# A change to a kernel

A Trainium2 kernel in Tile. Each change is traced through the code before it is run; then its result is given, and at the end why.

## The inputs

From the reference program:

~~~python
D_MODEL = 1024
BATCH = 1
SEQ = 512
DEPTH = 2
GRID_W = 64
CTX_LEN = 256
EPS = 1e-6
CONV_DIM = 512
CONV_WIDTH = 31
MLSTM_HEADS = 4
MLSTM_QK = 64
MLSTM_V = 128
MLSTM_CHUNK = 64
AB_SIZES = (CONV_DIM, CONV_DIM, MLSTM_HEADS * MLSTM_QK, MLSTM_HEADS * MLSTM_QK,
            MLSTM_HEADS * MLSTM_V, MLSTM_HEADS * MLSTM_V, 4 * MLSTM_HEADS)
AB_IN = sum(AB_SIZES)
AB_OUT = CONV_DIM + MLSTM_HEADS * MLSTM_V
MLA_HEADS = 16
MLA_Q_LORA = 512
MLA_KV_LORA = 256
MLA_NOPE = 64
MLA_ROPE = 32
MLA_V = 64
MLA_QK = MLA_NOPE + MLA_ROPE
MLA_IN = MLA_Q_LORA + MLA_KV_LORA + MLA_ROPE
ROPE_BASE = 10000.0
ATTN_BLOCK = 128
FFN_DIM = 2816
FFN_CONV_WIDTH = 3
DA_HEADS = 4
DA_HEAD_DIM = 64
DA_V_DIM = 2 * DA_HEAD_DIM
DA_QK = 2 * DA_HEADS * DA_HEAD_DIM
DA_WIDTH = DA_HEADS * DA_V_DIM
DIL_GROUPS = ((128, 1), (512, 4), (2048, 16))
DB_HEADS = 8
DB_HEAD_DIM = 64
DB_WIDTH = DB_HEADS * DB_HEAD_DIM
N_BRANCH = 2
FFN_HIDDEN = -(-8 * D_MODEL // (3 * 256)) * 256
Q_BLOCK = 128
def setup_inputs(seed=0):
    out = dict(first_inputs(seed))
    for name, value in second_inputs(seed + 1).items():
        if name != "x":
            out[name + "_2"] = value
    return out
def setup_inputs(seed=0):
    import zlib
    import numpy as np
    out = dict(_drawn_inputs(seed))
    spreads = {}
    factors = {'ab_ln_b': 4.162,
     'mla_q_norm': 8.0,
     'mla_q_gain': 8.0,
     'mla_k_gain': 8.0,
     'ffn_conv_b': 4.343}
    for name, (base, spread) in spreads.items():
        noise = np.random.default_rng([zlib.crc32(name.encode()), seed]).standard_normal(out[name].shape)
        drawn = base * np.exp(spread * noise) if base else spread * noise
        out[name] = jnp.asarray(drawn.astype(out[name].dtype))
    for name, factor in factors.items():
        out[name] = (out[name] * factor).astype(out[name].dtype)
    return out
~~~

## The kernel

This version passes the check below. Parts that the changes do not touch are left out, as marked.

~~~python
import math
from contextlib import ExitStack
import numpy as np
import concourse.bass as bass
import concourse.tile as tile
import concourse.bacc as bacc
from concourse import mybir
from concourse.bass_utils import run_bass_kernel_spmd
F32 = mybir.dt.float32
F32R = mybir.dt.float32r
AF = mybir.ActivationFunctionType
ALU = mybir.AluOpType
AX = mybir.AxisListType
PSUM = bass.MemoryType.PSUM
P = 128
D = 1024
KD = 8
T = 512
TC = 256
TA = T + TC
EPS = 1e-6
BIG = -1e30
FF = 2816
NF = 22
PARTS = (4, 4, 4, 4, 3, 3)
WC = 1024
GELU_C = 0.7978845608028654
CONVW = 31
SEQ_B = (1, 0, 5, 4, 3, 2)
_PAR = {}
# ... lines 31 to 42 left out
NPAR = _off
_CON = {}
# ... lines 45 to 51 left out
NCON = _off
def _consts():
    con = np.zeros((P, NCON), np.float32)
    def put(n, a):
        o, w = _CON[n]
        con[:, o : o + w] = a
# ... lines 58 to 78 left out
def _rope2():
    f32 = np.float32
    inv = (f32(1.0) / (f32(10000.0) ** (np.arange(0, 64, 2, dtype=f32) / f32(64)))).astype(f32)
    ang = np.arange(T, dtype=f32)[:, None] * inv[None, :]
    c, s = np.cos(ang).astype(f32).T, np.sin(ang).astype(f32).T
    cc = np.concatenate([c, c, c, c], 0)
    ss = np.concatenate([-s, s, -s, s], 0)
    return np.ascontiguousarray(np.stack([cc, ss], 1))
V0_STARTS = (0, 64, 192, 320, 384)
WIN = ((0, 1), (1, 2), (2, 3), (3, 4))
# ... lines 89 to 108 left out
def _chunks(w, kt, mc):
    k, m = w.shape
    a = w.reshape(k // (P * kt), kt, P, m // mc, mc)
    a = a.transpose(3, 0, 2, 1, 4)
    return np.ascontiguousarray(a).reshape(-1, P, kt * mc)
def _cols(v, n):
    return np.ascontiguousarray(np.asarray(v).reshape(n, P).T)
def host(inputs):
    g = {k: np.asarray(v) for k, v in inputs.items()}
    a = {}
    a["xT"] = np.ascontiguousarray(
        np.concatenate([g["ctx"][0], g["x"][0]], 0).T.reshape(KD, P, TA)
    )
    par = np.zeros((P, NPAR), np.float32)
    def put(n, v):
        o, w = _PAR[n]
        v = np.asarray(v)
        par[: v.shape[0], o : o + w] = v.reshape(v.shape[0], w)
# ... lines 127 to 206 left out
class Prog:
    def __init__(self, tc, I, dbg=None):
        self.tc, self.nc, self.I = tc, tc.nc, I
        self.dbg = dbg
        self.cnt = 0
    def par(self, n, lo=0, hi=None, rows=P):
        o, w = _PAR[n]
        return self.par_t[:rows, o + lo : o + (w if hi is None else hi)]
    def con(self, n):
        o, w = _CON[n]
        return self.con_t[:, o : o + w]
    def dump(self, name, aps):
        if self.dbg is None or name not in self.dbg:
            return
        for i, ap in enumerate(aps):
            self.nc.sync.dma_start(self.dbg[name][i], ap)
    def small(self, shape, name, dtype=F32):
        self.cnt += 1
        return self.sm.tile(shape, dtype, name=f"{name}_{self.cnt}", tag=name)
    def ps(self, tag="mm"):
        self.cnt += 1
        return self.psp.tile([P, 512], F32, name=f"ps_{tag}_{self.cnt}", tag=tag)
    def tl(self, pool, shape, tag, dtype=F32, bufs=None):
        self.cnt += 1
        return pool.tile(shape, dtype, name=f"{tag}_{self.cnt}", tag=tag, bufs=bufs)
    def raw(self, src, n=WC):
        t = self.tl(self.wp, [P, WC], "raw")
        self.nc.sync.dma_start(t[:, :n], src)
        return t
    def weights(self, src, n=WC):
        r = self.raw(src, n)
        h = self.tl(self.wp, [P, WC], "whi", F32R)
        l = self.tl(self.wp, [P, WC], "wlo", F32R)
        self.nc.scalar.copy(h[:, :n], r[:, :n])
        self.nc.vector.tensor_tensor(l[:, :n], r[:, :n], h[:, :n].bitcast(F32), ALU.subtract)
        return h, l
    def split(self, hi, lo, src, scale=None, bias=None):
        nc = self.nc
        if bias is not None:
            nc.scalar.activation(hi, src, AF.Identity, bias=bias)
            nc.vector.scalar_tensor_tensor(lo, src, bias, hi.bitcast(F32), ALU.add, ALU.subtract)
        elif scale is not None:
            nc.scalar.activation(hi, src, AF.Copy, scale=scale)
            nc.vector.scalar_tensor_tensor(lo, src, scale, hi.bitcast(F32), ALU.mult, ALU.subtract)
        else:
            nc.scalar.copy(hi, src)
            nc.vector.tensor_tensor(lo, src, hi.bitcast(F32), ALU.subtract)
    def mm3(self, out, a, b, first, last):
        mm = self.nc.tensor.matmul
        mm(out, a[0], b[0], start=first, stop=False)
        mm(out, a[0], b[1], start=False, stop=False)
        mm(out, a[1], b[0], start=False, stop=last)
    def fm(self, wts, rhs, segs, m=P, tag="mm"):
        mm = self.nc.tensor.matmul
        outs = [self.ps(tag) for _ in segs]
        n = len(wts)
        for k, (wh, wl, c) in enumerate(wts):
            xh, xl = rhs[k]
            for (w, x, f, s) in (
                (wh, xh, k == 0, False), (wh, xl, False, False), (wl, xh, False, k == n - 1)
            ):
                for o, (lo, hi) in zip(outs, segs):
                    mm(o[:m, : hi - lo], w[:, c : c + m], x[:, lo:hi], start=f, stop=s)
        return outs
    def tm(self, lhss, wts, n):
        mm = self.nc.tensor.matmul
        outs = [self.ps() for _ in lhss]
        for k, (wh, wl, c) in enumerate(wts):
            ws = slice(c, c + n)
            for o, lhs in zip(outs, lhss):
                ah, al = lhs[k]
                mm(o[:, :n], ah, wh[:, ws], start=(k == 0), stop=False)
                mm(o[:, :n], ah, wl[:, ws], start=False, stop=False)
                mm(o[:, :n], al, wh[:, ws], start=False, stop=(k == len(wts) - 1))
        return outs
    def rstd(self, blocks, dim, eps, name, src=None):
        nc = self.nc
        n = len(blocks)
        st = self.ps("st")
        for i, b in enumerate(blocks):
            nc.tensor.matmul(st[:, i : i + 1], b, self.ones[: b.shape[0], 0:1], start=True, stop=True)
        return self.rstd_of(st[:, :n], n, dim, eps, name)
    def rstd_of(self, ss, n, dim, eps, name):
        nc = self.nc
        v = self.small([P, n], "rv_" + name)
        nc.vector.tensor_scalar(v, ss, 1.0 / dim, eps, ALU.mult, ALU.add)
        r = self.small([P, n], "rs_" + name)
        nc.gpsimd.tensor_tensor(r, v, self.nhalf[:, :n], ALU.pow)
        return r
    def over(self, cols, out, mat="I"):
        for i, c in enumerate(cols):
            self.nc.tensor.matmul(
                out[:, i * P : (i + 1) * P], c.to_broadcast([P, P]), self.con(mat), start=True, stop=True
            )
        return out
    def squares(self, pool, tiles, n, tag="sq", acc_tag="sqacc"):
        nc = self.nc
        acc = self.tl(pool, [P, n], acc_tag)
        for k, x in enumerate(tiles):
            if k == 0:
                nc.scalar.activation(acc, x, AF.Square)
            else:
                s = self.tl(pool, [P, n], tag)
                nc.scalar.activation(s, x, AF.Square)
                nc.gpsimd.tensor_tensor(acc, acc, s, ALU.add)
        return acc
    def silu_c(self):
        nc = self.nc
        th = self.small([P, 16], "cth")
        cs = self.par_t[:, _PAR["c"][0] : _PAR["c"][0] + 16]
        nc.scalar.activation(th, cs, AF.Tanh, scale=0.5)
        s = self.small([P, 16], "csl")
        nc.vector.scalar_tensor_tensor(s, th, 1.0, cs, ALU.add, ALU.mult)
        nc.vector.memset(self.sc, 0.0)
        for i in range(2):
            nc.vector.tensor_scalar_mul(self.sc[:, :, i : i + 1], s[:, 8 * i : 8 * i + 8].unsqueeze(2), 0.5)
    def ada(self, layer, ch):
        nc = self.nc
        ps = self.ps("st")
# ... lines 326 to 336 left out
        mp = self.ps("st")
# ... lines 338 to 348 left out
    def m(self, layer, s, d, i):
        return self.mod[layer][:, 8 * s + d, i : i + 1]
    def modulated(self, pool, layer, s, x, hs, name, ctx=True):
# ... lines 352 to 356 left out
        Rl = self.ps("st")
# ... lines 358 to 360 left out
        if ctx:
            Rc = self.ps("st")
            self.over([r[:, i : i + 1] for i in range(2)], Rc)
            segs.append((0, TC, 1, Rc))
        for k in range(KD):
            t = self.tl(pool, [P, TA], "ht")
            for a, b, i, R in segs:
# ... lines 368 to 371 left out
    SEG = [(TC, TA), (0, TC)]
    def fmk(self, src, rhs, segs, n=KD):
        wh, wl = self.weights(src, n * P)
        return self.fm([(wh, wl, P * k) for k in range(n)], rhs, segs)
    def mixer0(self, x, hs):
        nc, tc, I = self.nc, self.tc, self.I
        SEG = self.SEG
        with tc.tile_pool(name="m0hm", bufs=1) as hmp:
            hm = [hmp.tile([P, TA], F32, name=f"hm{h}") for h in range(4)]
            with tc.tile_pool(name="m0a", bufs=1) as mp, tc.tile_pool(name="m0t", bufs=2) as tp:
                gh, gl = self.weights(I["ab_gt"][0], 128)
                G16 = self.tl(tp, [P, TA], "GB")[:16]
                og = self.fm([(gh, gl, 16 * k) for k in range(KD)], hs, SEG, m=16)
                for o, (a, b) in zip(og, SEG):
                    nc.scalar.activation(
                        G16[:, a:b], o[:16, : b - a], AF.Identity, bias=self.par("gate_bias", rows=16)
# ... lines 388 to 390 left out
                for i in range(4):
                    t = mp.tile([P, TA], F32, name=f"qk{i}")
                    for o, (a, b) in zip(self.fmk(I["ab_fm"][i], hs, SEG), SEG):
                        nc.scalar.activation(t[:, a:b], o[:, : b - a], AF.Copy, scale=1.0 if i < 2 else 0.125)
                    qk.append(t)
                wv = [self.weights(I["ab_v"][i]) for i in range(4)]
                os = self.tm(
                    [[(h[0][:, b * P : b * P + P], h[1][:, b * P : b * P + P]) for h in hs] for b in range(6)],
                    [(wv[k // 2][0], wv[k // 2][1], 512 * (k % 2)) for k in range(KD)], 512,
                )
                v1 = []
                for tb, o in enumerate(os):
                    t = mp.tile([P, 4, 129], F32, name=f"v1_{tb}")
# ... lines 404 to 408 left out
            with tc.tile_pool(name="m0b", bufs=1) as mp, tc.tile_pool(name="m0c", bufs=2) as tp:
                cw = mp.tile([P, 4 * CONVW], F32, name="cw")
# ... lines 411 to 415 left out
                for j in range(4):
                    th = self.tl(tp, [P, TA], "cth")
                    for o, (a, b) in zip(self.fmk(I["ab_fm"][12 + j], hs, SEG), SEG):
                        nc.scalar.activation(th[:, a:b], o[:, : b - a], AF.Tanh, scale=0.5)
                    nc.vector.scalar_tensor_tensor(th, th, 1.0, hm[j], ALU.add, ALU.mult)
                    hl = [mp.tile([P, TA], F32R, name=f"mx{j}{i}") for i in range(2)]
# ... lines 422 to 426 left out
                self.dump("mix", [t.bitcast(F32) for hl in mix for t in hl])
                for d in range(KD):
                    for o, (a, b), i in zip(self.fmk(I["ab_o"][d], mix, SEG), SEG, (0, 1)):
                        nc.vector.scalar_tensor_tensor(
                            x[d][:, a:b], o[:, : b - a], self.m(0, 2, d, i), x[d][:, a:b], ALU.mult, ALU.add
                        )
    def conv31(self, mp, tp, j, hs, cw):
        nc = self.nc
        SEG = self.SEG
        L = TA + 15
# ... lines 437 to 441 left out
        th = self.tl(tp, [P, TA], "cth")
        for (a, b), pa, pg, d in zip(SEG, oa, og, (30 + TC, 15)):
            nc.scalar.activation(th[:, a:b], pg[:, : b - a], AF.Tanh, scale=0.5)
            nc.vector.scalar_tensor_tensor(
                up[:, d : d + b - a], th[:, a:b], 1.0, pa[:, : b - a], ALU.add, ALU.mult
            )
        acc = mp.tile([P, L], F32, name=f"conv{j}")
# ... lines 449 to 464 left out
    def conv_norm(self, tp, accs, mix):
        nc = self.nc
        L = TA + 15
# ... lines 468 to 472 left out
        st = self.ps("st")
# ... lines 474 to 477 left out
        def both(cols):
            l, c = self.ps("st"), self.ps("st")
            self.over([cols[:, 2 + i : 3 + i] for i in range(4)], l)
            self.over([cols[:, i : i + 1] for i in range(2)], c)
            return ((TC, TA, TC + 15, l), (0, TC, 0, c))
        R = both(mu)
        q = self.tl(tp, [P, L], "up")
        nc.gpsimd.memset(q[:, TC : TC + 15], 0.0)
        for j in range(4):
            t = self.tl(tp, [P, L], "convt") if j else q
            for a, b, o, r in R:
                nc.vector.tensor_tensor(accs[j][:, o : o + b - a], accs[j][:, o : o + b - a], r[:, : b - a], ALU.subtract)
                nc.scalar.activation(t[:, o : o + b - a], accs[j][:, o : o + b - a], AF.Square)
                if j:
                    nc.gpsimd.tensor_tensor(q[:, o : o + b - a], q[:, o : o + b - a], t[:, o : o + b - a], ALU.add)
        rs = self.rstd([q[:, o : o + P] for o in offs], 512, EPS, "c6")
        R = both(rs)
        for j in range(4):
# ... lines 496 to 506 left out
    def gates0(self, mp, tp, G16):
        nc = self.nc
        pt = self.ps("st")
        for tb in range(6):
            nc.tensor.transpose(pt[:, 16 * tb : 16 * tb + 16], G16[:, tb * P : tb * P + P], self.con("I")[:16, :16])
        gt = mp.tile([P, 6, 2, 2, 4], F32, name="gt")
        nc.scalar.copy(gt.rearrange("p t d x h -> p (t d x h)"), pt[:, :96])
        f = mp.tile([P, 6, 2, 4], F32, name="g_f")
        z = mp.tile([P, 48], F32, name="g_z")
        e = mp.tile([P, 48], F32, name="g_e")
        z2 = mp.tile([P, 48], F32, name="g_z2")
        p = mp.tile([P, 48], F32, name="g_p")
# ... lines 519 to 532 left out
        LI = self.tl(tp, [P, TA], "S768", bufs=4)[:36]
        LF = self.tl(tp, [P, TA], "S768", bufs=4)[:36]
# ... lines 535 to 537 left out
                o = self.ps("st")
                for i in range((b - a) // P):
                    sb = s0 + i
                    nc.tensor.matmul(o[0:4, i * P : i * P + P], src(sb, 0), self.con("I"), start=True, stop=True)
# ... lines 542 to 549 left out
        F_ = self.tl(tp, [P, TA], "GB")[:36]
# ... lines 551 to 554 left out
        T3 = mp.tile([P, 3, 6, 36], F32, name="g_T3")
        for xi, src in enumerate((LI, LF, F_)):
            o = self.ps("st")
            for sb in range(6):
                nc.tensor.transpose(o[:, 36 * sb : 36 * sb + 36], src[:, sb * P : sb * P + P], self.con("I")[:36, :36])
            nc.scalar.copy(T3[:, xi].rearrange("p t c -> p (t c)"), o[:, :216])
        o = self.ps("st")
        ov = o[:, :72].rearrange("p (x t h) -> p x t h", x=3, t=6)
        nc.tensor.matmul(ov, self.con("J"), T3[:, :, :, 32:36], start=True, stop=True)
        TB = mp.tile([P, 3, 6, 4], F32, name="g_TB")
        nc.scalar.copy(TB.rearrange("p x t h -> p (x t h)"), o[:, :72])
        FLO = mp.tile([P, 6, 2, 4], F32, name="g_FLO")
# ... lines 567 to 569 left out
        def gcol(d, h, tb):
            return T3[:, 0, tb, h : h + 1] if d == 0 else TB[:, 0, SEQ_B[tb], h : h + 1]
        def Gcol(d, h, tb):
            return T3[:, 1, tb, h : h + 1] if d == 0 else T3[:, 1, SEQ_B[tb], 32 + h : 33 + h]
        return gcol, Gcol, FLO
    def mlstm(self, tp, q, k_, v1, gate, hm):
        nc = self.nc
        gcol, Gcol, FLO = gate
        for h in range(4):
            r0 = 64 * (h % 2)
            qh, kh = q[h // 2][r0 : r0 + 64], k_[h // 2][r0 : r0 + 64]
            S = {}
            GB = []
            for d in range(2):
                l, c = self.ps("st"), self.ps("st")
# ... lines 585 to 633 left out
            for ib in range(6):
# ... lines 635 to 637 left out
                for d in range(2):
# ... lines 639 to 643 left out
                    for n, j in enumerate(js):
                        s, va = S[d, j]
                        nc.tensor.matmul(
                            o[:, :129], s[:, ib * P - va : ib * P - va + P], v1[j][:, h, :],
                            start=(n == 0), stop=(n == len(js) - 1),
                        )
                    pn.append(o)
# ... lines 651 to 657 left out
                nc.scalar.activation(sq, hs[:, ib, :], AF.Square, accum_out=ss[:, ib : ib + 1])
            rs = self.rstd_of(ss, 6, 128, EPS, "l6")
            nc.vector.tensor_tensor(hs, hs, rs.unsqueeze(2).to_broadcast([P, 6, P]), ALU.mult)
            for a, b in ((0, TC), (TC, TA)):
                pt = self.ps("st")
                for i in range((b - a) // P):
                    nc.tensor.transpose(pt[:, i * P : i * P + P], hs[:, a // P + i, :], self.con("I"))
                nc.vector.tensor_scalar_mul(hm[h][:, a:b], pt[:, : b - a], self.par("head_gain", h, h + 1))
    def conv_ffn(self, layer, x, hs, ctx, out=None):
        nc, tc, I = self.nc, self.tc, self.I
        segs = self.SEG if ctx else self.SEG[:1]
        lo = 0 if ctx else TC
        W = TA - lo
        with tc.tile_pool(name=f"f{layer}", bufs=1) as fp:
            j0 = 0
            pend = None
            dn = 0
            for pi, kt in enumerate(PARTS):
                hid = []
                for j in range(j0, j0 + kt):
                    hid.append(self.ffn_pair(fp, layer, j, hs, segs, lo, W))
                j0 += kt
                if pend is not None:
                    self.ffn_down(layer, *pend, x, segs, lo, out)
                pend = (pi, hid, dn)
                dn += kt * P * D
                for ch in self.ada_todo[layer][pi]:
                    self.ada(*ch)
            self.ffn_down(layer, *pend, x, segs, lo, out)
    def ffn_pair(self, fp, layer, j, hs, segs, lo, W):
# ... lines 688 to 691 left out
        y = self.tl(fp, [P, W], "fy")
        for (a, b), o in zip(segs, og):
            a, b, n = a - lo, b - lo, b - a
            nc.scalar.activation(
# ... lines 696 to 703 left out
        nc.vector.scalar_tensor_tensor(t, t, 1.0, y, ALU.add, ALU.mult)
        for (a, b), o in zip(segs, ov):
            a, b, n = a - lo, b - lo, b - a
            nc.vector.scalar_tensor_tensor(t[:, a:b], t[:, a:b], 0.5, o[:, :n], ALU.mult, ALU.mult)
# ... lines 708 to 710 left out
    def ffn_down(self, layer, pi, hid, off, x, segs, lo, out):
        nc = self.nc
        kt = len(hid)
        n = kt * 256
        segs = [(a - lo, b - lo) for a, b in segs]
        for m2 in range(4):
            src = self.I[f"fdn{layer}"][off + m2 * P * n : off + (m2 + 1) * P * n].rearrange("(p c) -> p c", p=P)
            wh, wl = self.weights(src, n)
            for mi in range(2):
                d = 2 * m2 + mi
                os = self.fm([(wh, wl, 256 * k + P * mi) for k in range(kt)], hid, segs)
                for o, (a, b), i in zip(os, segs, (0, 1)):
                    xs = x[d][:, lo + a : lo + b]
                    dst = xs if out is None or pi < len(PARTS) - 1 else out[d]
                    nc.vector.scalar_tensor_tensor(dst, o[:, : b - a], self.m(layer, 5, d, i), xs, ALU.mult, ALU.add)
    def mixer1a(self, mp, hs):
        nc, tc, I = self.nc, self.tc, self.I
        SEG = self.SEG
        if True:
            cq = [[mp.tile([P, T], F32R, name=f"cq{k}{i}") for i in range(2)] for k in range(4)]
            ckv = [[mp.tile([P, TA], F32R, name=f"ckv{k}{i}") for i in range(2)] for k in range(2)]
            KR = mp.tile([P, 6, 32], F32, name="KR")
            krs = mp.tile([P, 6], F32, name="krs")
            with tc.tile_pool(name="m1t", bufs=2) as tp, self.psums(5, 3):
                acc = self.tl(tp, [P, TA], "sqa")
                for k in range(2):
                    s = acc if k == 0 else self.tl(tp, [P, TA], "sqt")
                    for o, (a, b) in zip(self.fmk(I["m_ckv"][k], hs, SEG), SEG):
                        self.split(ckv[k][0][:, a:b], ckv[k][1][:, a:b], o[:, : b - a], scale=self.par("kv_norm", k, k + 1))
                        nc.scalar.activation(s[:, a:b], o[:, : b - a], AF.Square)
# ... lines 741 to 743 left out
                kr = self.tl(tp, [32, TA], "kr")
                for o, (a, b) in zip(self.fm([(wh, wl, 32 * k) for k in range(KD)], hs, SEG, m=32), SEG):
                    nc.scalar.copy(kr[:, a:b], o[:32, : b - a])
                pt = self.ps("st")
                for tb in range(6):
                    nc.tensor.transpose(pt[:, 32 * tb : 32 * tb + 32], kr[:, tb * P : tb * P + P], self.con("I")[:32, :32])
# ... lines 750 to 755 left out
                for n in ("q", "k"):
                    tb_ = mp.tile([P, 4, 4, 16], F32, name=f"rt_{n}")
# ... lines 758 to 783 left out
    def mixer1b(self, x):
        nc, tc, I = self.nc, self.tc, self.I
        cq, ckv, KR, krs, rc, rq, tabs = self.lat
        if True:
            with tc.tile_pool(name="m1b", bufs=2) as tp, self.psums(2, 2, 2):
                for qd in range(4):
                    K, V = self.mla_kv(tp, qd, ckv, rc, KR, krs)
# ... lines 791 to 799 left out
    def mla_kv(self, tp, qd, ckv, rc, KR, krs):
# ... lines 801 to 803 left out
        for tb in range(6):
            sl = slice(tb * P, tb * P + P)
            (o,) = self.tm([[(c[0][:, sl], c[1][:, sl]) for c in ckv]], [(w[0], w[1], 512 * k) for k in range(2)], 512)
            v = self.tl(tp, [P, 256], "V", bufs=10)
            nc.scalar.activation(v, o[:, 256:512], AF.Copy, scale=rc[:, tb : tb + 1])
# ... lines 809 to 826 left out
    def mla_q(self, tp, qd, cq, rq, tab):
        nc = self.nc
        ws = [self.weights(self.I["m_uq"][qd * 2 + i], 768) for i in range(2)]
        Qs, scs = [], []
        for tb in range(4):
            sl = slice(tb * P, tb * P + P)
            (o,) = self.tm(
                [[(c[0][:, sl], c[1][:, sl]) for c in cq]],
                [(ws[k // 2][0], ws[k // 2][1], 384 * (k % 2)) for k in range(4)], 384,
            )
            q = self.tl(tp, [P, 4, 96], "Q", bufs=7)
# ... lines 838 to 855 left out
    def mla_pair(self, tp, K, V, Q, qs, h0):
# ... lines 857 to 862 left out
                pt = self.ps("st")
# ... lines 864 to 867 left out
            pt = self.ps("st")
# ... lines 869 to 874 left out
        for g in range(2):
            pTs = []
            for i, h in enumerate((h0, h0 + 1)):
                pT = self.tl(tp, [P, 6, 256], "pT", bufs=3)
                pTs.append(pT)
                for qi in range(2):
                    qb = 2 * g + qi
                    s = self.psp.two()
                    for c in range(2):
                        nc.tensor.matmul(
# ... lines 885 to 896 left out
                    )
                    rs = self.small([P, 1], "rsm")
                    nc.vector.reciprocal(rs, sm)
                    nc.vector.tensor_scalar_mul(p, p, rs)
                    for a, n in ((0, 4), (4, 2)):
                        pt = self.ps("st")
# ... lines 903 to 918 left out
        return hl
    def prenorm(self, tp, x, g, xg):
        nc = self.nc
        acc = self.tl(tp, [P, T], "nacc", bufs=1)
        for k in range(KD):
            self.split(xg[k][0], xg[k][1], x[k], scale=self.par(g, k, k + 1))
            if k == 0:
                nc.scalar.activation(acc, x[k], AF.Square)
            else:
                s = self.tl(tp, [P, T], "nsq")
                nc.scalar.activation(s, x[k], AF.Square)
                nc.gpsimd.tensor_tensor(acc, acc, s, ALU.add)
        return acc
    def postnorm(self, tp, x, y, acc, g):
        nc = self.nc
        r = self.rstd([acc[:, i * P : i * P + P] for i in range(4)], D, EPS, "x4")
        R = self.ps("st")
        self.over([r[:, i : i + 1] for i in range(4)], R)
        for k in range(KD):
            nc.vector.scalar_tensor_tensor(y[k], y[k], self.par(g, k, k + 1), R, ALU.mult, ALU.mult)
            nc.vector.tensor_tensor(x[k], x[k], y[k], ALU.add)
    def rope(self, tp, ps, tag, bufs):
        nc = self.nc
        raw = self.tl(tp, [P, T], "rraw")
# ... lines 943 to 952 left out
    def mixer2(self, l, x):
        nc, tc, I = self.nc, self.tc, self.I
        with ExitStack() as right:
            with tc.tile_pool(name=f"mxg{l}", bufs=1) as gp:
                xg = [[gp.tile([P, T], F32R, name=f"xg{k}{i}") for i in range(2)] for k in range(KD)]
                tab = gp.tile([P, 2, T], F32, name="rope2")
                nc.sync.dma_start(tab, I["rope2"])
                R = gp.tile([P, T], F32, name="R")
                with tc.tile_pool(name=f"mn{l}", bufs=2) as tp:
                    acc = self.prenorm(tp, x, f"mix_pre{l}", xg)
                    av = acc.rearrange("p (i b) -> p i b", b=4)
                    r = self.rstd(
                        [acc[:, i * P : i * P + P] for i in range(4)] + [av[:, :, b] for b in range(4)]
                        + [acc[:, s : s + P] for s in V0_STARTS], D, EPS, "x13",
                    )
                    Rp = self.ps("st")
                    self.over([r[:, i : i + 1] for i in range(4)], Rp)
                    nc.scalar.copy(R, Rp)
                with tc.tile_pool(name=f"mo{l}", bufs=1) as op:
                    of = [op.tile([P, T], F32, name=f"of{k}") for k in range(8)]
                    with tc.tile_pool(name=f"ma{l}", bufs=2) as ap:
                        nc.vector.tensor_tensor(tab, tab, R.unsqueeze(1).to_broadcast([P, 2, T]), ALU.mult)
                        self.CR, self.SR = tab[:, 0], tab[:, 1]
                        dm = ap.tile([P, 4, T], F32, name="dmask", bufs=1)
                        nc.sync.dma_start(dm, I["dmask"])
                        lam = self.lam(l)
                        va = self.values(ap, l, 0, xg, [slice(b * P, b * P + P) for b in range(4)], r, 0)
                        for h in range(4):
                            self.diff_head(ap, l, h, xg, va, lam, of[h])
                        cl = [slice(b, T, 4) for b in range(4)]
                        v0 = self.values(ap, l, 1, xg, [slice(s, s + P) for s in V0_STARTS], r, 8)
                        v1 = self.values(ap, l, 2, xg, cl, r, 4)
                        v2 = self.values(ap, l, 3, xg, cl, r, 4)
                        for hp in range(4):
                            self.dil_pair(ap, l, hp, xg, (v0, v1, v2), dm, of[4 + hp])
                    mp = right.enter_context(tc.tile_pool(name=f"mg{l}", bufs=1, side="right"))
                    mg = [[mp.tile([P, T], F32R, name=f"mg{k}{i}") for i in range(2)] for k in range(KD)]
                    with tc.tile_pool(name=f"mm{l}", bufs=1) as tp:
                        o2 = []
                        for k in range(8):
                            hl = [tp.tile([P, T], F32R, name=f"oh{k}{i}") for i in range(2)]
                            self.split(hl[0], hl[1], of[k])
                            o2.append(hl)
                        oa, ob = o2[:4], o2[4:]
                        self.merge(tp, l, xg, R, oa, ob, mg)
            with tc.tile_pool(name=f"my{l}", bufs=2) as tp:
                ys = [tp.tile([P, T], F32, name=f"y{k}", bufs=1) for k in range(KD)]
                acc = self.tl(tp, [P, T], "nacc", bufs=1)
                for d in range(KD):
                    (o,) = self.fmk(I[f"d_wo{l}"][d], mg, [(0, T)])
                    nc.scalar.copy(ys[d], o)
                    if d == 0:
                        nc.scalar.activation(acc, o, AF.Square)
                    else:
                        s = self.tl(tp, [P, T], "nsq")
                        nc.scalar.activation(s, o, AF.Square)
                        nc.gpsimd.tensor_tensor(acc, acc, s, ALU.add)
                self.postnorm(tp, x, ys, acc, f"mix_post{l}")
    def merge(self, tp, l, xg, R, oa, ob, mg):
        nc, I = self.nc, self.I
        for m2 in range(4):
            wa = self.weights(I[f"d_wa{l}"][m2])
            wb = self.weights(I[f"d_wb{l}"][m2])
            for mi in range(2):
                d = 2 * m2 + mi
                gts = []
                for w, o in ((wa, oa), (wb, ob)):
                    (q,) = self.fm([(w[0], w[1], 256 * k + P * mi) for k in range(4)], o, [(0, T)])
                    gts.append(q)
                for i in range(2):
                    (gq,) = self.fmk(I[f"d_gt{l}"][2 * d + i], xg, [(0, T)])
                    gt = self.tl(tp, [P, T], "gt", bufs=3)
                    nc.vector.tensor_tensor(gt, gq, R, ALU.mult)
                    nc.scalar.activation(gt, gt, AF.Tanh, scale=0.5)
                    nc.vector.scalar_tensor_tensor(gt, gt, 1.0, gts[i], ALU.add, ALU.mult)
                    gts[i] = gt
                nc.gpsimd.tensor_tensor(gts[0], gts[0], gts[1], ALU.add)
                self.split(mg[d][0], mg[d][1], gts[0], scale=0.5)
    def lam(self, l):
        nc = self.nc
        p = self.par(f"lam{l}").rearrange("p (a b c) -> p a b c", a=2, b=2)
        t = self.tl(self.sm, [P, 2, 64], "lmt", bufs=1)
        nc.vector.tensor_tensor(t, p[:, :, 0, :], p[:, :, 1, :], ALU.mult)
        s = self.small([P, 2], "lms")
        nc.vector.tensor_reduce(s, t, AX.X, ALU.add)
        nc.scalar.activation(s, s, AF.Exp)
        out = self.small([P, 1], "lam")
        init = 0.8 - 0.6 * math.exp(-0.3 * l)
        nc.vector.tensor_tensor(out, s[:, 1:2], s[:, 0:1], ALU.subtract)
        nc.vector.tensor_scalar_add(out, out, -init)
        return out
    def values(self, ap, l, vi, xg, sls, r, r0):
        nc = self.nc
        ws = [self.weights(self.I[f"d_v{l}"][4 * vi + i]) for i in range(4)]
        os = self.tm(
            [[(a[0][:, sl], a[1][:, sl]) for a in xg] for sl in sls],
            [(ws[k // 2][0], ws[k // 2][1], 512 * (k % 2)) for k in range(KD)], 512,
        )
        out = []
        for i, o in enumerate(os):
            v = self.tl(ap, [P, T], "v", bufs=13)
            if i % 2:
                nc.scalar.activation(v, o, AF.Copy, scale=r[:, r0 + i : r0 + i + 1])
            else:
                nc.vector.tensor_scalar_mul(v, o, r[:, r0 + i : r0 + i + 1])
            out.append(v)
        return out
    def diff_head(self, ap, l, h, xg, va, lam, of):
        nc = self.nc
        ident = self.con("I")
        qk = []
        for i in range(2):
            (o,) = self.fmk(self.I[f"d_qk{l}"][2 * h + i], xg, [(0, T)])
            qk.append(self.rope(ap, o, "qk", 9))
        q, k = qk
        aT = self.tl(ap, [P, 4, T], "pT")
        for qb in range(4):
            sm = self.small([P, 2], "dsm")
            ps_ = []
            for c in range(2):
                s = self.ps("st")
                nc.tensor.matmul(
                    s, q[64 * c : 64 * c + 64, qb * P : qb * P + P], k[64 * c : 64 * c + 64, :], start=True, stop=True
                )
                mx = self.small([P, 1], "mx")
                nc.vector.tensor_reduce(mx, s, AX.X, ALU.max)
                nc.vector.tensor_scalar_mul(mx, mx, -0.125)
                p = self.tl(ap, [P, T], "p", bufs=4)
                nc.scalar.activation(p, s, AF.Exp, bias=mx, scale=0.125, accum_out=sm[:, c : c + 1])
                ps_.append(p)
            rs = self.small([P, 2], "drs")
            nc.vector.reciprocal(rs, sm)
            nc.vector.tensor_tensor(rs[:, 1:2], rs[:, 1:2], lam, ALU.mult)
            nc.vector.tensor_scalar_mul(ps_[1], ps_[1], rs[:, 1:2])
            nc.vector.scalar_tensor_tensor(ps_[0], ps_[0], rs[:, 0:1], ps_[1], ALU.mult, ALU.add)
            pt = self.ps("st")
            for kb in range(4):
                nc.tensor.transpose(pt[:, kb * P : kb * P + P], ps_[0][:, kb * P : kb * P + P], ident)
            nc.scalar.copy(aT[:, :, qb * P : qb * P + P], pt.rearrange("p (k q) -> p k q", k=4))
        o = self.ps()
        for kb in range(4):
            nc.tensor.matmul(o, va[kb][:, h * P : h * P + P], aT[:, kb, :], start=(kb == 0), stop=(kb == 3))
        ot = self.tl(ap, [P, T], "p", bufs=4)
        nc.scalar.activation(ot, o, AF.Copy, scale=self.par(f"subln{l}"))
        sq = self.tl(ap, [P, T], "p", bufs=4)
        nc.scalar.activation(sq, o, AF.Square)
        r = self.rstd([sq[:, i * P : i * P + P] for i in range(4)], P, 1e-5, "x4")
        R = self.ps("st")
        self.over([r[:, i : i + 1] for i in range(4)], R)
        init = 0.8 - 0.6 * math.exp(-0.3 * l)
        nc.vector.scalar_tensor_tensor(of, ot, 1.0 - init, R, ALU.mult, ALU.mult)
    def dil_pair(self, ap, l, hp, xg, vs, dm, of):
        nc = self.nc
        ident = self.con("I")
        t = []
        for i in range(6):
            (o,) = self.fmk(self.I[f"l_qk{l}"][6 * hp + i], xg, [(0, T)])
            t.append(self.rope(ap, o, "qk", 9))
        pTs = []
        for c in range(2):
            r0 = 64 * c
            pT = self.tl(ap, [P, 4, 4, P], "pT")
            pTs.append(pT)
            cv = [a[r0 : r0 + 64].rearrange("p (i b) -> p i b", b=4) for a in t]
            for b in range(4):
                s = self.ps("st")
                k0 = t[1][r0 : r0 + 64]
                for w in range(4):
                    a0, a1 = (V0_STARTS[i] for i in WIN[w])
                    lhs = cv[0][:, 32 * w : 32 * w + 32, b]
                    so = s[32 * w : 32 * w + 32]
                    if a1 - a0 == P:
                        nc.tensor.matmul(so[:, :256], lhs, k0[:, a0 : a0 + 256], start=True, stop=True)
                    else:
                        nc.tensor.matmul(so[:, :P], lhs, k0[:, a0 : a0 + P], start=True, stop=True)
                        nc.tensor.matmul(so[:, P:256], lhs, k0[:, a1 : a1 + P], start=True, stop=True)
                for g in (1, 2):
                    nc.tensor.matmul(
                        s[:, P + P * g : 2 * P + P * g], cv[2 * g][:, :, b], cv[2 * g + 1][:, :, b], start=True, stop=True
                    )
                p = self.tl(ap, [P, T], "p", bufs=4)
                mx = self.small([P, 1], "mx")
                nc.vector.tensor_tensor_reduce(p, s, dm[:, b], 1.0, -3e38, ALU.add, ALU.max, mx)
                nc.vector.tensor_scalar_mul(mx, mx, -0.125)
                sm = self.small([P, 1], "sm")
                nc.scalar.activation(p, p, AF.Exp, bias=mx, scale=0.125, accum_out=sm)
                rs = self.small([P, 1], "rsm")
                nc.vector.reciprocal(rs, sm)
                nc.vector.tensor_scalar_mul(p, p, rs)
                pt = self.ps("st")
                for j in range(4):
                    nc.tensor.transpose(pt[:, j * P : j * P + P], p[:, j * P : j * P + P], ident)
                nc.scalar.copy(pT[:, :, b, :], pt.rearrange("p (k q) -> p k q", k=4))
        o = self.ps()
        nc.vector.memset(o, 0.0)
        ov = o.rearrange("p (b i) -> p b i", b=4)
        mm = nc.tensor.matmul
        hs = (2 * hp, 2 * hp + 1)
        for w in range(4):
            for half in range(2):
                for c, h in enumerate(hs):
                    mm(
                        ov[64 * c : 64 * c + 64, :, 32 * w : 32 * w + 32], vs[0][WIN[w][half]][:, 64 * h : 64 * h + 64],
                        pTs[c][:, half, :, 32 * w : 32 * w + 32], start=False, stop=False, skip_group_check=True,
                    )
        for b in range(4):
            for g in (1, 2):
                for c, h in enumerate(hs):
                    mm(
                        ov[64 * c : 64 * c + 64, b, :], vs[g][b][:, 64 * h : 64 * h + 64], pTs[c][:, g + 1, b, :],
                        start=False, stop=(g == 2), skip_group_check=True,
                    )
        nc.vector.tensor_copy(of.rearrange("p (i b) -> p b i", b=4), ov)
    def ffn2(self, l, x):
        nc, tc, I = self.nc, self.tc, self.I
        with tc.tile_pool(name=f"sf{l}", bufs=1) as fp, tc.tile_pool(name=f"st{l}", bufs=2) as tp:
            xg = [[fp.tile([P, T], F32R, name=f"fg{k}{i}") for i in range(2)] for k in range(KD)]
            acc = self.prenorm(tp, x, f"ffn_pre{l}", xg)
            r = self.rstd([acc[:, i * P : i * P + P] for i in range(4)], D, EPS, "x4")
            Rp = self.ps("st")
            self.over([r[:, i : i + 1] for i in range(4)], Rp)
            R = fp.tile([P, T], F32, name="fR")
            nc.scalar.copy(R, Rp)
            ys = [fp.tile([P, T], F32, name=f"fy{k}") for k in range(KD)]
            acc = self.tl(tp, [P, T], "nacc", bufs=1)
            def pair(j):
                (g,) = self.fmk(I[f"sup{l}"][2 * j], xg, [(0, T)])
                (u,) = self.fmk(I[f"sup{l}"][2 * j + 1], xg, [(0, T)])
                gs = self.tl(tp, [P, T], "gs")
                nc.vector.tensor_tensor(gs, g, R, ALU.mult)
                th = self.tl(tp, [P, T], "th")
                nc.scalar.activation(th, gs, AF.Tanh, scale=0.5)
                nc.vector.scalar_tensor_tensor(gs, th, 1.0, gs, ALU.add, ALU.mult)
                nc.vector.tensor_tensor(th, u, R, ALU.mult)
                nc.vector.scalar_tensor_tensor(gs, gs, 0.5, th, ALU.mult, ALU.mult)
                hl = [self.tl(tp, [P, T], "hid", F32R, bufs=16) for _ in range(2)]
                self.split(hl[0], hl[1], gs)
                return hl
            def down(pi, hid, off):
                kt = len(hid)
                n = kt * 256
                for m2 in range(4):
                    src = I[f"sdn{l}"][off + m2 * P * n : off + (m2 + 1) * P * n].rearrange("(p c) -> p c", p=P)
                    wh, wl = self.weights(src, n)
                    for mi in range(2):
                        d = 2 * m2 + mi
                        (o,) = self.fm([(wh, wl, 256 * k + P * mi) for k in range(kt)], hid, [(0, T)])
                        if pi == 0:
                            nc.scalar.copy(ys[d], o)
                            continue
                        nc.vector.tensor_tensor(ys[d], o, ys[d], ALU.add)
                        if pi == len(PARTS) - 1:
                            if d == 0:
                                nc.scalar.activation(acc, ys[d], AF.Square)
                            else:
                                s = self.tl(tp, [P, T], "nsq")
                                nc.scalar.activation(s, ys[d], AF.Square)
                                nc.gpsimd.tensor_tensor(acc, acc, s, ALU.add)
            j0 = dn = 0
            pend = None
            for pi, kt in enumerate(PARTS):
                hid = [pair(j) for j in range(j0, j0 + kt)]
                j0 += kt
                if pend is not None:
                    down(*pend)
                pend = (pi, hid, dn)
                dn += kt * P * D
            down(*pend)
            self.postnorm(tp, x, ys, acc, f"ffn_post{l}")
    def psums(self, mm, st, two=0):
        return Psums(self, mm, st, two)
    def run(self, out, stop=None):
        nc, tc, I = self.nc, self.tc, self.I
        self.NPOOL = 10
        self.stop = stop
        with (
            tc.tile_pool(name="cons", bufs=1) as cp,
            tc.tile_pool(name="small", bufs=4) as self.sm,
            tc.tile_pool(name="w", bufs=3) as self.wp,
        ):
            self.par_t = cp.tile([P, NPAR], F32, name="par")
            self.con_t = cp.tile([P, NCON], F32, name="con")
            nc.sync.dma_start(self.par_t, I["par"])
            nc.sync.dma_start(self.con_t, I["con"])
            self.ones = cp.tile([P, 1], F32, name="ones")
            nc.vector.memset(self.ones, 1.0)
            self.nhalf = cp.tile([P, 64], F32, name="nhalf")
            nc.vector.memset(self.nhalf, -0.5)
            self.sc = cp.tile([P, 8, 32], F32, name="sc")
            self.mod = [cp.tile([P, 48, 2], F32, name=f"mod{l}") for l in range(2)]
            self.silu_c()
            self.ada_todo = {0: [[(1, 2 * i), (1, 2 * i + 1)] for i in range(6)], 1: [[]] * 6}
            with ExitStack() as late:
                x2 = self.block1(late)
                if x2 is None:
                    return
                self.dump("x1f", x2)
                with self.psums(5, 3):
                    for l in range(2):
                        self.mixer2(l, x2)
                        self.dump(f"y{l}", x2)
                        self.ffn2(l, x2)
                        self.dump(f"y{l}f", x2)
                if out is not None:
                    for k in range(KD):
                        nc.sync.dma_start(out[k], x2[k])
    def block1(self, late):
        nc, tc, I = self.nc, self.tc, self.I
        with tc.tile_pool(name="x1", bufs=1) as xp:
            x = []
            for k in range(KD):
                t = xp.tile([P, TA], F32, name=f"x{k}")
                nc.sync.dma_start(t, I["xT"][k])
                x.append(t)
            def hs():
                return [[self.tl(self.hp, [P, TA], "h", F32R) for _ in range(2)] for _ in range(KD)]
            def norm(layer, s, ctx=True):
                h = hs()
                with tc.tile_pool(name=f"n{layer}{s}", bufs=2) as tp:
                    self.modulated(tp, layer, s, x, h, "", ctx)
                return h
            with tc.tile_pool(name="h1", bufs=16) as self.hp:
                with self.psums(6, 2):
                    for ch in range(4):
                        self.ada(0, ch)
                    h = norm(0, 0)
                    self.dump("h0", [t.bitcast(F32) for hl in h for t in hl])
                    self.mixer0(x, h)
                    self.dump("x0", x)
                    if self.stop == "x0":
                        return None
                    self.conv_ffn(0, x, norm(0, 3), True)
                    self.dump("x0f", x)
                    if self.stop == "x0f":
                        return None
                    h = norm(1, 0)
                m1 = ExitStack()
                self.mixer1a(m1.enter_context(tc.tile_pool(name="m1", bufs=1, side="right")), h)
            with m1:
                self.mixer1b(x)
                self.dump("x1", [t[:, TC:TA] for t in x])
                if self.stop == "x1":
                    return None
            with tc.tile_pool(name="h2", bufs=16) as self.hp:
                xp = late.enter_context(tc.tile_pool(name="x2", bufs=1, side="right"))
                x2 = [xp.tile([P, T], F32, name=f"xx{k}") for k in range(KD)]
                with self.psums(6, 2):
                    self.conv_ffn(1, x, norm(1, 3, False), False, x2)
        return x2
class Psums:
    def __init__(self, prog, mm, st, two):
        self.prog, self.n, self.cnt = prog, {"mm": mm, "st": st, "two": two}, 0
        self.pools = {}
    def __enter__(self):
        self.cms = []
        for k, n in self.n.items():
            if n:
                self.prog.cnt += 1
                cm = self.prog.tc.tile_pool(name=f"ps{k}{self.prog.cnt}", bufs=n, space=PSUM)
                self.pools[k] = cm.__enter__()
                self.cms.append(cm)
        self.before = getattr(self.prog, "psp", None)
        self.prog.psp = self
        return self
    def __exit__(self, *e):
        for cm in reversed(self.cms):
            cm.__exit__(*e)
        self.prog.psp = self.before
    def tile(self, shape, dt, name, tag):
        return self.pools[tag].tile(shape, dt, name=name, tag=tag)
    def two(self):
        self.prog.cnt += 1
        return self.pools["two"].tile([P, 2, 512], F32, name=f"two_{self.prog.cnt}", tag="two")
def kernel(**inputs):
    arrays = host(inputs)
    nc = bacc.Bacc("TRN2", target_bir_lowering=False, num_devices=1)
    ins = {k: nc.dram_tensor("in_" + k, list(v.shape), F32, kind="ExternalInput").ap() for k, v in arrays.items()}
    out = nc.dram_tensor("out_0_dram", [KD, P, T], F32, kind="ExternalOutput").ap()
    with tile.TileContext(nc) as tc:
        Prog(tc, ins).run(out)
    r = run_bass_kernel_spmd(nc, [{"in_" + k: v for k, v in arrays.items()}], core_ids=[0])
    y = np.asarray(r.results[0]["out_0_dram"]).reshape(D, T)
    return np.ascontiguousarray(y.T).reshape(1, T, D)
~~~

## The check

Each version is built for the chip and then run in the instruction-level simulator with its race detector on. The run must end, and the outputs must be finite and agree with the reference within bounds. A version can fail by a data race, a semaphore race, a deadlock, NaN or inf, wrong values, a read of memory that it has not written, or a refusal by the build. The simulator fills memory that was never written with NaN and refuses most reads of bytes that still belong to an earlier tile. Tile gives a tile its slot at its first write; tiles of one tag take their slots in the order in which the code first writes them, while other ready work may be reordered; a deadlock over slots is found when the kernel is built. The race detector takes semaphore waits and drains, with what follows from them, as order. Queue order serves between TensorE's matmuls and transposes, except in the row-tile case below; on another engine it does not order a compute instruction's write after an earlier compute instruction's read, whatever the distance. It also counts as data races, when nothing orders them, two engines on one PSUM bank and 32-partition quadrant, reads included; two matmuls from different row tiles of one tiling mode into one bank and quadrant; and two Pool instructions in which different Q7 cores both read or both write the same 16 partitions, the cores being counted from each operand's start partition. A wait on an engine's compute instruction covers its earlier compute instructions. Most reads of SBUF or PSUM bytes last written under another tensor's name are refused, padding included.

## Change 1, to the kernel above

~~~diff
--- before.py
+++ after.py
@@ -1044,10 +1044,12 @@
     def values(self, ap, l, vi, xg, sls, r, r0):
         nc = self.nc
         ws = [self.weights(self.I[f"d_v{l}"][4 * vi + i]) for i in range(4)]
-        os = self.tm(
-            [[(a[0][:, sl], a[1][:, sl]) for a in xg] for sl in sls],
-            [(ws[k // 2][0], ws[k // 2][1], 512 * (k % 2)) for k in range(KD)], 512,
-        )
+        os = []
+        for part in (sls[:3], sls[3:]) if len(sls) > 4 else (sls,):
+            os += self.tm(
+                [[(a[0][:, sl], a[1][:, sl]) for a in xg] for sl in part],
+                [(ws[k // 2][0], ws[k // 2][1], 512 * (k % 2)) for k in range(KD)], 512,
+            )
         out = []
         for i, o in enumerate(os):
             v = self.tl(ap, [P, T], "v", bufs=13)
@@ -1089,7 +1091,7 @@
             for kb in range(4):
                 nc.tensor.transpose(pt[:, kb * P : kb * P + P], ps_[0][:, kb * P : kb * P + P], ident)
             nc.scalar.copy(aT[:, :, qb * P : qb * P + P], pt.rearrange("p (k q) -> p k q", k=4))
-        o = self.ps()
+        o = self.ps("pv")
         for kb in range(4):
             nc.tensor.matmul(o, va[kb][:, h * P : h * P + P], aT[:, kb, :], start=(kb == 0), stop=(kb == 3))
         ot = self.tl(ap, [P, T], "p", bufs=4)
@@ -1143,7 +1145,7 @@
                 for j in range(4):
                     nc.tensor.transpose(pt[:, j * P : j * P + P], p[:, j * P : j * P + P], ident)
                 nc.scalar.copy(pT[:, :, b, :], pt.rearrange("p (k q) -> p k q", k=4))
-        o = self.ps()
+        o = self.ps("pv")
         nc.vector.memset(o, 0.0)
         ov = o.rearrange("p (b i) -> p b i", b=4)
         mm = nc.tensor.matmul
@@ -1219,8 +1221,8 @@
                 dn += kt * P * D
             down(*pend)
             self.postnorm(tp, x, ys, acc, f"ffn_post{l}")
-    def psums(self, mm, st, two=0):
-        return Psums(self, mm, st, two)
+    def psums(self, mm, st, two=0, pv=0):
+        return Psums(self, mm, st, two, pv)
     def run(self, out, stop=None):
         nc, tc, I = self.nc, self.tc, self.I
         self.NPOOL = 10
@@ -1247,7 +1249,7 @@
                 if x2 is None:
                     return
                 self.dump("x1f", x2)
-                with self.psums(5, 3):
+                with self.psums(4, 3, 0, 1):
                     for l in range(2):
                         self.mixer2(l, x2)
                         self.dump(f"y{l}", x2)
@@ -1300,8 +1302,8 @@
                     self.conv_ffn(1, x, norm(1, 3, False), False, x2)
         return x2
 class Psums:
-    def __init__(self, prog, mm, st, two):
-        self.prog, self.n, self.cnt = prog, {"mm": mm, "st": st, "two": two}, 0
+    def __init__(self, prog, mm, st, two, pv):
+        self.prog, self.n, self.cnt = prog, {"mm": mm, "st": st, "two": two, "pv": pv}, 0
         self.pools = {}
     def __enter__(self):
         self.cms = []
~~~

### Trace

1. The diff, hunk by hunk.
 - `values`: one `self.tm` call becomes two when `sls` has more than 4 entries (3 slices, then the rest). It touches "mm" PSUM tiles and the weight tags "raw", "whi", "wlo".
 - `diff_head`: the output `o` moves from tag "mm" to "pv".
 - `dil_pair`: the output `o` moves from tag "mm" to "pv".
 - `psums`: takes a fourth count, `pv=0`, and passes it on.
 - `run`: `self.psums(5, 3)` becomes `self.psums(4, 3, 0, 1)`.
 - `Psums.__init__`: takes `pv` and adds the key "pv" to `self.n`.

2. Bank budget. `[P, 512]` F32 is 2048 bytes per partition, one bank. The new call gives mm 4, st 3, two 0, pv 1, so 8 banks. The Trainium skill's PSUM page gives 8 banks of 2 KiB per partition, so it fits exactly. `if n:` skips "two". The other callers, `psums(6, 2)`, `psums(5, 3)` in `mixer1a` and `psums(2, 2, 2)`, get pv 0 and create no such pool.

3. Does anything ask for "pv" where no pool exists? `self.ps("pv")` appears in `diff_head` and `dil_pair` only. Both are called from `mixer2`, which runs inside `with self.psums(4, 3, 0, 1):`. `Psums.tile` looks up `self.pools[tag]`, and "pv" is there. The lookup works.

4. Does a single "pv" slot block? In `diff_head`, `o` is written by four matmuls, kb 0 to 3, and read by two ScalarE activations into `ot` and `sq`. After these it can be released, and nothing before the release needs another "pv" tile. The next head's first matmul waits for both reads. In `dil_pair`, `nc.vector.memset(o, 0.0)` is the first write, the matmuls follow, and `tensor_copy` to `of` is the last reader. The chain is straight.

5. Does the bank's history harm the `start=False` matmuls in `dil_pair`? The memset writes zeros over all 512 columns and 128 partitions of the tile. With a bit set, the matmul adds onto 0; with it clear, it overwrites, and later ones add. The skill's PSUM page names this idiom as sound on trn2. The slot's earlier user changes only the bits, so the sum is the same.

6. Do other users of "mm" live with 4 banks? `merge` holds two results `q` and then one `gq` at a time, so 3. `pair` in `ffn2` holds `g` and `u`, so 2. `down` holds 1, and `rope` receives one `o`. These fit.

7. `values` with 4 slices: `va`, `v1`, `v2`. `len(sls) > 4` is false, so `part` is the whole list. `tm` makes 4 tiles and the pool has 4 slots. The loop is k outermost, so w0 serves k = 0, 1, then w1, w2, w3. The weight pool is `tc.tile_pool(name="w", bufs=3)`, and `weights` passes no `bufs`, so "whi" and "wlo" have 3 slots each. w3 takes w0's slot after the k = 1 matmuls, the last readers of w0. The 4 accumulators are all progressing by then, so this call runs.

8. `values` with 5 slices: `v0`, `V0_STARTS = (0, 64, 192, 320, 384)`. `part` is `sls[:3]`, then `sls[3:]`: tiles o0, o1, o2, then o3, o4. The evacuation loop `for i, o in enumerate(os)` comes after both. That is 5 "mm" tiles over 4 slots. Is that alone fatal? o0's readers, `tensor_scalar_mul(v, o, ...)` on VectorE, depend only on o0's matmuls. Ready work may be ordered ahead of o4's first write, so o0 could be evacuated and its bank handed on. By bank count alone there is a way out, provided o0 can finish.

9. Can o0 finish? o0's last matmuls, k = 6 and 7, read `ws[3]`. `ws[3]`'s `h` needs a slot of tag "whi". The three slots hold w0, w1 and w2.

10. Who must read w0, w1, w2 before one is released? The first part reads w0 at k = 0, 1, w1 at k = 2, 3, and w2 at k = 4, 5. The second part is a fresh `tm` with the same `ws`, so it reads w0 again at its own k = 0, 1 for both o3 and o4, and likewise w1 and w2. A release depends on all accessors of the tile, so none of the three goes free before o4's matmuls on it.

11. Could the second part go first under reordering? o3 can take the fourth bank and run k = 0 to 5. o4's first matmul, `mm(o[:, :n], ah, wh[:, ws], start=(k == 0), ...)`, needs a fifth bank. Banks are held by o0, o1, o2, o3. The first three are released only after evacuation, which follows their k = 7 matmuls, which read w3. o3 also ends with w3. First writes within a tag keep code order, so o4 cannot take a bank before o0 to o2.

12. The circle closes: w3's first write waits for the release of w0, w1 or w2. Each of those waits for o4's matmuls, o4 waits for a bank from o0 to o3, and each of these needs w3. "wlo" has the same circle. Could a leftover from outside free a slot? Earlier users of "whi" and of "mm" only finish and give back, and with all of them gone the count is still 3 weights and 4 banks. Later tiles come after in order. Nothing breaks it.

13. The old code took 5 banks at once and shared one k sweep, so w0 was dead after k = 1. The split removes that sharing. The call is reached in layer 0 of `mixer2`, after the four `diff_head` calls.

14. Weighing. Left-out lines (`rope`, `mla_*` and others) are not needed for this circle. Steps 2 to 7 show no other fault. The slot circle in step 12 holds in every order the scheduler may choose and is met while the kernel is built, before any value is computed. The forecast is a deadlock over the "whi"/"wlo" and "mm" slots in the `v0` call.

Verdict before the run: it deadlocks (chance of passing: 3 in 100).

### Result

The version deadlocked.

~~~text
DeadlockException: Deadlock detected!
Tile raw_3152_16251 (needed by I-16252, InstDMACopy from kernel.py::234) is waiting for a slot of tag 'raw' of pool 'w' (bufs=3); all of that tag's slots are held by raw_3133_16098, raw_3146_16239, raw_3149_16245.
Tile whi_3134_16100 (needed by I-16102, InstTensorCopy from kernel.py::240) is waiting for a slot of tag 'whi' of pool 'w' (bufs=3); all of that tag's slots are held by whi_3125_16082, whi_3128_16088, whi_3131_16094.
Tile ps_mm_3140_16180 (needed by I-16184, InstMatmult from kernel.py::278) is waiting for a slot of tag 'mm' of pool 'psmm2854' (bufs=4); all of that tag's slots are held by ps_mm_3136_16104, ps_mm_3137_16105, ps_mm_3138_16106, ps_mm_3139_16179.
Tile ps_pv_3371_17430 (needed by I-17431, InstMemset from kernel.py::1149) is waiting for a slot of tag 'pv' of pool 'pspv2856' (bufs=1); all of that tag's slots are held by ps_pv_3278_16949.
If the tiles on a line above must be live at the same time, raise bufs= for their tag or give some of them another tag.
  line 1333, in kernel: with tile.TileContext(nc) as tc:
~~~

## Trying a fix

Step 12 found this. whi_3134 is w3, kept out by w0 to w2 (whi_3125, 3128, 3131); ps_mm_3140 is o4, kept out by o0 to o3 (ps_mm_3136 to 3139). The raw and pv lines follow from it. Each part needs its own weight tiles.

~~~diff
--- before.py
+++ after.py
@@ -1044,7 +1044,7 @@
     def values(self, ap, l, vi, xg, sls, r, r0):
         nc = self.nc
-        ws = [self.weights(self.I[f"d_v{l}"][4 * vi + i]) for i in range(4)]
         os = []
         for part in (sls[:3], sls[3:]) if len(sls) > 4 else (sls,):
+            ws = [self.weights(self.I[f"d_v{l}"][4 * vi + i]) for i in range(4)]
             os += self.tm(
                 [[(a[0][:, sl], a[1][:, sl]) for a in xg] for sl in part],
~~~

The first part's w0 is free after its k = 1 matmuls, so its w3 gets a slot and o0 to o2 finish without the second part. Their evacuations depend on nothing later, so o0's bank can go to o4. No pool grows and the sums are unchanged. The remaining risk is that the evacuations stand after o4's matmuls in code and must be scheduled ahead; the message's later pending tiles suggest that such work does proceed. Chance of passing: 92 in 100.

The patched version passed the check.

The run confirms that fresh weights for each part free the first `tm` from the second, and that evacuations standing after o4's matmuls can still hand on a bank; the patched version was not run on a chip. The patch cures the fault and keeps the split and the "pv" bank. It gives up the single load: the five-slice call now loads and splits its four weight chunks twice. The sentence "Each part needs its own weight tiles" is too strict: a fourth slot for each of "whi" and "wlo" would also let w3 in and open the circle, if SBUF has the room, which was not tried.

## Why change 1 failed

The deciding rule is that a slot goes free only after every reader of its tile, while first writes within a tag keep code order. The order of first writes is in the check's text, and the message shows w0 to w2 and o0 to o3 still holding their slots. Before the change, five banks and one k sweep served the `v0` call: each weight was dead after its two k steps, and w3 needed nothing from a later sweep.

On a chip. The build stops while the instructions are being ordered, so no program exists and nothing reaches a chip.

The trace in hindsight. The forecast was right. Steps 8 to 12 decided it, and the message confirms the holders that steps 9 to 11 derived. Step 5 is wrong in one clause: the slot's earlier user changes the bank's data as well as its bits. The memset overwrites that data, so the step's conclusion stands. It does not list "wlo", which step 12 said "has the same circle"; that follows from the code, since `weights` takes both tags together. The patched version bears out step 8: it still has five results over four banks, evacuated after both sweeps in the code, and it passes once the second sweep no longer holds the first one's weights.

To carry over. When a matmul sweep over several weight tiles is split in two, count the weight slots against the weights that the second sweep reads again, and ask whether the first sweep's results can finish and be evacuated before the second needs their PSUM banks.
